# A change to a kernel

A Trainium2 kernel in raw Bass. Each change is traced through the code before it is run; then its result is given, and at the end why.

## The inputs

From the reference program:

~~~python
D_MODEL = 1024
BATCH = 1
SEQ = 1024
DEPTH = 2
DEC_BATCH = 8
DEC_SEQ = 1
PAST_LEN = 8192
PAGE_SIZE = 128
N_MIXERS = 2
N_S5_LAYERS = (DEPTH + 1) // 2
N_CONV_LAYERS = DEPTH // 2
S5_WIDTH = D_MODEL
S5_GROUP_CH = 16
S5_GROUPS = S5_WIDTH // S5_GROUP_CH
S5_STATE = 64
D_CONV = D_MODEL
CONV_W = 3
D_FF = 2816
ALPHA = (2.0 * DEPTH) ** 0.25
BETA = (8.0 * DEPTH) ** -0.25
LN_EPS = 1e-5
kernel_name = "hybrid_s5_shortconv_convffn_decode_step"
~~~

The reference program's inputs, by name, type and shape:

~~~text
x_prompt: float32 [1, 1024, 1024]
x_sample: float32 [8, 1, 1024]
c_prompt: float32 [1, 1024]
c_sample: float32 [8, 1024]
state_s5_re: float32 [1, 8, 64, 64]
state_s5_im: float32 [1, 8, 64, 64]
state_conv: float32 [1, 8, 2, 1024]
state_ffn: float32 [2, 8, 2, 5632]
w_ada: float32 [1024, 12288]
b_ada: float32 [12288]
s5_w_in: float32 [1, 1024, 1024]
s5_lam_re: float32 [1, 64, 64]
s5_lam_im: float32 [1, 64, 64]
s5_log_dt: float32 [1, 64]
s5_b_re: float32 [1, 64, 64, 16]
s5_b_im: float32 [1, 64, 64, 16]
s5_c_re: float32 [1, 64, 16, 64]
s5_c_im: float32 [1, 64, 16, 64]
s5_d: float32 [1, 1024]
s5_w_glu: float32 [1, 1024, 2048]
sc_w_in: float32 [1, 1024, 3072]
sc_conv_w: float32 [1, 3, 1024]
sc_w_out: float32 [1, 1024, 1024]
ffn_w_up: float32 [2, 1024, 5632]
ffn_conv_w: float32 [2, 3, 5632]
ffn_conv_b: float32 [2, 5632]
ffn_w_down: float32 [2, 2816, 1024]
ln_g: float32 [2, 2, 1024]
ln_b: float32 [2, 2, 1024]
~~~

## The kernel

This version passes the check below. Parts that the changes do not touch are left out, as marked.

~~~python
import math
from contextlib import ExitStack
import numpy as np
import concourse.bass as bass
from concourse import mybir
F32 = mybir.dt.float32
F32R = mybir.dt.float32r
I32 = mybir.dt.int32
ALU = mybir.AluOpType
ACT = mybir.ActivationFunctionType
D = 1024
KC = 8
SEQ = 1024
NS = 8
NT = SEQ + NS
TH = NT // 3
PT2 = SEQ - 2 * TH
DFF = 2816
FC = DFF // 128
# ... lines 20 to 24 left out
NCH = SEQ // L
ALPHA = 4.0 ** 0.25
EPS = 1e-5
U_S5, U_GLU, U_UP, U_SC = 8, 16, 4, 6
NU = U_S5 + U_GLU + 2 * (FC * 2 + FC) + 8 * 3 + 8
UP_GLU = U_S5
UP_F0 = UP_GLU + U_GLU
UP_SC = UP_F0 + 2 * FC
UP_F1 = UP_SC + 24
N_GLU = U_S5
N_F0 = N_GLU + U_GLU
N_SC = N_F0 + 3 * FC
N_F1 = N_SC + 32
D_F0, D_SC = 0, 24 * (FC // 2)
D_F1 = D_SC + 24 * 4
C_F0, C_SC, C_F1 = 0, FC, FC + 8
PK = 1024 + 1152 + 1024 + 256 + 256
PK_WT, PK_CA, PK_ROT, PK_BD, PK_CD = 0, 1024, 2176, 3200, 3456
KPH = 9
def bc(ap, shape):
    return ap.to_broadcast(shape)
def trunk_kernel(nc, xT, cT, wada, bada, wstream, lam, bT, cS, dT, h0T, ident, eye16, pmask, lnp,
                 cwf, cwc, stf, stc, yT, sfin, ssm, fb, fs1, cb, cs1):
    ctx = ExitStack()
    with ctx:
        def sem(name):
            return ctx.enter_context(nc.semaphore(name))
        def sb(name, shape, dt=F32, stack=ctx):
            return stack.enter_context(nc.sbuf_tensor(name, shape, dt))
        pack_dram = nc.dram_tensor("s5_pack", (KC, 128, PK), F32, kind="Internal").ap()
        k0_dram = nc.dram_tensor("s5_k0", (KC, 128, 128), F32, kind="Internal").ap()
        HH = sb("HH", [128, KC, NT], F32R)
        HL = sb("HL", [128, KC, NT], F32R)
        RAW = sb("RAW", [128, 2, 1024])
        WH = sb("WH", [128, 4, 1024], F32R)
        WL = sb("WL", [128, 4, 1024], F32R)
        MOD = sb("MOD", [128, 96, 9])
        BADA = sb("BADA", [128, 96])
        SC = sb("SC", [128, KC, 9])
# ... lines 64 to 69 stand in the diff
        STC = sb("STC", [128, KC, 2, NS])
        CB = sb("CB", [128, KC, 10])
        early = ExitStack()
        UALL = sb("UALL", [128, KC, NT], F32, early)
# ... lines 74 to 86 left out
        CR = sb("CR", [128, 2, NP_, GC], F32, ea)
# ... lines 88 to 101 left out
        PKB = sb("PKB", [128, PK], F32, eb)
# ... lines 103 to 105 left out
        TQ = sb("TQ", [128, 4, 4, NCH], F32, eb)
        GS = sb("GS", [128, 2, 4, NCH + 1], F32, eb)
        TT = sb("TT", [128, 8, 128], F32, eb)
        UM = sb("UM", [128, 4, NS], F32, eb)
        SQ_ = sb("SQ_", [128, 8, 4 * NS], F32, eb)
        YT = UTOK[:, :, :, :].rearrange("p a b c -> p (a b c)").rearrange("p (s n) -> p s n", s=L)
# ... lines 112 to 117 stand in the diff
        CWF = sb("CWF", [128, FC, 2, 4])
        STF = sb("STF", [128, FC * 2, 2, NS])
        FB = sb("FB", [128, FC * 2, 10])
        FSA = sb("FSA", [128, KC, NS])
        SMP = sb("SMP", [128, 2, KC, NS])
        U0, U1 = ROWS[:, 0, :], ROWS[:, 1, :]
        T0, T1 = ROWS[:, 2, 0:NT], ROWS[:, 3, 0:NT]
        rows_flat = ROWS[:, :, :].rearrange("p a b -> p (a b)")
        LSQ = rows_flat[:, 0:KC * TH].rearrange("p (k t) -> p k t", k=KC)
        LT = rows_flat[:, KC * TH:KC * TH + 4 * TH].rearrange("p (k t) -> p k t", k=4)
        BK = [ctx.enter_context(nc.psum_tensor(f"bank{i}", [128, 512], F32)) for i in range(8)]
# ... lines 129 to 137 left out
        s_hi = sem("unit_hi_written")
        s_unit = sem("unit_split")
        s_up = sem("up_bank_done")
        s_ev = sem("up_bank_taken")
        s_down = sem("down_bank_done")
        s_dev = sem("down_bank_taken")
        s_h = sem("h_ready")
# ... lines 145 to 162 left out
        s_wtl = sem("wt_loaded")
# ... lines 164 to 186 left out
        s_g2 = sem("hidden_chunk_ready")
        s_xr = sem("residual_ready")
        s_mean = sem("mean_done")
# ... lines 190 to 200 stand in the diff
        N_CST = 15
        block = ctx.enter_context(nc.Block())
        @block.sync
        def _(sp):
# ... lines 205 to 209 left out
            def load_unit(n, slot):
                sp.wait_ge(s_unit, n - 1)
                sp.dma_start(RAW[:, slot, :], wstream[bass.ds(n, 1), :, :].rearrange("a p n -> p (a n)"))\
                    .then_inc(s_raw[slot], 16)
            def load_ada(blk, slot, first=False):
                if not first:
                    sp.wait_ge(s_ada, blk - 3)
                sp.dma_start(ADA[:, slot, :], wada[bass.ds(blk, 1), :, :].rearrange("a p n -> p (a n)"))\
                    .then_inc(s_adain[slot], 16)
# ... lines 219 to 243 left out
            sp.wait_ge(s_pk, 16 * KC)
            sp.wait_ge(s_ones, 3)
# ... lines 246 to 256 stand in the diff
                kd = k0_dram[bass.ds(j, 1), :, :].rearrange("a (g c) n -> c (a g) n", c=GC)
# ... lines 258 to 274 stand in the diff
            sp.wait_ge(s_out, 32)
            sp.dma_start(X[:, :, :], xT).then_inc(s_xl, 16)
            sp.dma_start(CWF[:, :, :, :], cwf[0]).then_inc(s_late, 16)
            sp.dma_start(STF[:, :, :, :], stf[0]).then_inc(s_late, 16)
            with sp.Fori(0, 4) as a:
                for b in range(4):
                    load_ada(80 + 4 * a + b, b)
                    load_unit(12 + 4 * a + b, b % 2)
# ... lines 283 to 298 stand in the diff
                pool.wait_ge(s_raw[slot % 2], 8 * (n - slot % 2) + 16)
                pool.tensor_tensor(WH[:, slot, :], RAW[:, slot % 2, :], bc(ZERO[:, :], [128, 1024]), ALU.add).then_inc(s_hi, 1)
                pool.wait_ge(s_hi, n + 1)
                pool.tensor_tensor(WL[:, slot, :], RAW[:, slot % 2, :], WH[:, slot, :].bitcast(F32), ALU.subtract)\
                    .then_inc(s_unit, 1)
            R = PKA[:, PK_ROT:PK_ROT + 1024].rearrange("p (a b c) -> p a b c", a=2, b=4)
# ... lines 305 to 307 left out
            def rotations(j, first):
                if not first:
                    pool.wait_ge(s_pk, 16 * j)
                for lv in range(7):
# ... lines 312 to 320 left out
                    last = pool.tensor_tensor(R[:, 1, :, m:2 * m], t[2], t[3], ALU.add)
                    if lv < 6:
                        pool.drain()
                last.then_inc(s_rtab, 1)
# ... lines 325 to 328 left out
            pool.wait_ge(s_up, 3)
            split_unit(4, 0)
            for j in range(1, KC):
                rotations(j, False)
                pool.wait_ge(s_up, 3 * (j + 1))
# ... lines 334 to 338 left out
            with pool.Fori(0, 3) as a:
                for b in range(4):
                    pool.wait_ge(s_up, 3 * (4 * a + b) + 3 * 9)
                    split_unit(12 + 4 * a + b, b)
            def users():
                out = [(s_up, 3 * (n + 1)) for n in range(N_F0)]
                def phase(up, dn, groups, ups):
                    seq, u, g = [], up, 0
                    def ups_(k):
                        nonlocal u
                        for _ in range(k):
                            u += 1
                            seq.append((s_up, 3 * u))
                    ups_(ups)
                    for g in range(1, groups):
                        ups_(ups)
                        seq.extend([(s_down, dn + 24 * g)] * 2)
                    seq.extend([(s_down, dn + 24 * groups)] * 2)
                    return seq
                out += phase(UP_F0, D_F0, FC // 2, 4)
                out += phase(UP_SC, D_SC, 4, 6)
# ... lines 360 to 363 left out
            def straight(lo, hi):
                for n in range(lo, hi):
                    pool.wait_ge(*used[n - 4])
                    split_unit(n, n % 4)
            def looped(lo, count):
                with pool.Fori(0, count) as a:
                    for q in range(12):
                        s, v = used[lo + q - 4]
                        step = 24 if s is s_up else 48
# ... lines 373 to 381 stand in the diff
        def _(pe):
            pe.wait_ge(s_cst, 16 * N_CST)
            pe.wait_ge(s_silu, 1)
            pe.wait_ge(s_ones, 1)
            def ada_block(blk, slot, bank, col, inst):
                pe.wait_ge(s_adain[slot], 16 * inst)
                for k in range(KC):
# ... lines 389 to 400 stand in the diff
                    for k in range(KC):
                        wh = WH[:, slot, 128 * k:128 * (k + 1)]
                        wl = WL[:, slot, 128 * k:128 * (k + 1)]
                        hh, hl = HH[:, k, TH * t:TH * (t + 1)], HL[:, k, TH * t:TH * (t + 1)]
                        pe.matmul(o, wh, hh, start=k == 0, stop=False)
# ... lines 406 to 427 stand in the diff
            def s5_param(j):
                pe.wait_ge(s_w, j + 1)
# ... lines 430 to 448 left out
            for n in range(KC):
                up_unit(n, n % 4, n, wait_bank=n >= 2)
# ... lines 451 to 454 left out
            def s5_inputs(j, ada, first=False):
# ... lines 456 to 474 left out
                pe.wait_ge(s_wtl, 32 * (j + 1))
# ... lines 476 to 522 left out
            def scan_step(j, first):
                pe.wait_ge(s_adaev, j + 1)
                s5_inputs(j + 1, j, first)
                s5_outputs(j)
                s5_toeplitz(j + 1)
# ... lines 528 to 537 left out
            with pe.Fori(0, 4) as a:
                for q in range(4):
# ... lines 540 to 563 stand in the diff
                        for h in range(2):
                            for q in range(up_n):
                                off = up_n + per * h + q
                                up_unit(n0 + off + 2 * per * a, (n0 + off) % 4, u0 + up_n * (h + 1) + q + 2 * up_n * a)
                            off = 2 * up_n + per * h
                            down_pair(n0 + off + 2 * per * a, (n0 + off) % 4, d0 + 24 * h + 48 * a,
                                      c0 + 2 * h + 2 + 4 * a, 2 * h)
                else:
                    for i in range(groups - 1):
                        for q in range(up_n):
                            off = up_n + per * i + q
                            up_unit(n0 + off, (n0 + off) % 4, u0 + up_n * (i + 1) + q)
                        off = 2 * up_n + per * i
# ... lines 577 to 591 stand in the diff
            act.activation(SC[:, :, :], SC[:, :, :], ACT.Silu).then_inc(s_silu, 1)
            act.wait_ge(s_adaev, 1)
            for k in range(KC):
                act.wait_ge(s_xin, 16 * (k + 1))
                act.activation(HH[:, k, 0:SEQ], XSA[:, 0:SEQ], ACT.Identity, bias=MOD[:, k, 0:1],
                               scale=LC[:, 0, k:k + 1]).then_inc(s_hx, 1)
            def take_u(n, par):
                for t in range(3):
                    act.wait_ge(s_up, 3 * n + t + 1)
                    act.activation(UALL[:, n, TH * t:TH * (t + 1)],
                                   BK[3 * par + t][:, 0:TH], ACT.Copy).then_inc(s_ev, 1)
            def take_params(j):
# ... lines 604 to 610 left out
                act.activation(PKA[:, PK_BD:PK_BD + 256], BK[7][:, 0:256], ACT.Copy).then_inc(s_bdtev, 1)
# ... lines 612 to 614 left out
            def s5_stage(j, first):
                act.activation(UF[:, :, :], UALL[:, bass.ds(j, 1), 0:SEQ].rearrange("p a (n s) -> p (a s) n", s=L),
                               ACT.Copy).then_inc(s_uf, 1)
                for h in range(2):
                    act.wait_ge(s_tok, 2 * j + h + 1)
                    act.activation(UTOK[:, :, 4 * h:4 * h + 4, :].rearrange("p g s c -> p s g c"),
                                   BK[4 + h][:, :].rearrange("p (s g c) -> p s g c", s=4, g=8), ACT.Copy).then_inc(s_tokev, 1)
# ... lines 622 to 647 left out
            def glu_rows(n, first):
                if not first:
                    act.wait_ge(s_row, n)
                for t in range(3):
                    act.wait_ge(s_up, 3 * UP_GLU + 6 * n + t + 1)
                    act.activation(T0[:, TH * t:TH * (t + 1)], BK[t][:, 0:TH], ACT.Copy).then_inc(s_ev, 1)
                for t in range(3):
                    act.wait_ge(s_up, 3 * UP_GLU + 6 * n + 3 + t + 1)
                    act.activation(T1[:, TH * t:TH * (t + 1)], BK[3 + t][:, 0:TH], ACT.Sigmoid).then_inc(s_ev, 1)
            glu_rows(0, True)
# ... lines 658 to 685 stand in the diff
                            act.activation(FB[:, bass.ds(row, 1), :].rearrange("p a b -> p (a b)"), b[:, TH - 10:TH], ACT.Copy)
                        act.activation(Tr[:, TH * t:TH * (t + 1)], b[:, 0:TH], ACT.Identity,
                                       bias=cwr[:, bass.ds(row, 1), 3:4].rearrange("p a b -> p (a b)"),
                                       scale=cwr[:, bass.ds(row, 1), 2:3].rearrange("p a b -> p (a b)")).then_inc(s_ev, 1)
            def ffn_gelu(c_all, slot, c_gelu):
                act.wait_ge(s_conv, c_gelu)
                act.activation(T1, T1, ACT.Gelu_apprx_tanh).then_inc(s_gelu, 1)
# ... lines 693 to 703 stand in the diff
            def short_conv(u0, c0):
                for c in range(8):
                    act.wait_ge(s_g2, c0 + c)
# ... lines 707 to 713 stand in the diff
                    act.wait_ge(s_prod, c0 + c + 1)
                    act.activation(GH[:, c % 4, :], T0, ACT.Copy).then_inc(s_ghi, 1)
            layer_norm(0, False)
            act.wait_ge(s_late, 32)
            act.wait_ge(s_h, 3)
            ffn(UP_F0, C_F0, 0)
            layer_norm(1, False)
            act.wait_ge(s_h, 6)
# ... lines 722 to 729 left out
            act.wait_ge(s_h, 9)
# ... lines 731 to 733 left out
        def _(dve):
            ts, tt, stt = dve.tensor_scalar, dve.tensor_tensor, dve.scalar_tensor_tensor
            fence = dve.drain
            M, A, S_ = ALU.mult, ALU.add, ALU.subtract
# ... lines 738 to 864 left out
            def take_ada(wait, bank, blk0, n):
                dve.wait_ge(s_ada, wait)
                tt(MOD[:, bass.ds(blk0, n), :], BK[bank][:, 0:9 * n].rearrange("p (a b) -> p a b", a=n),
                   bc(BADA[:, bass.ds(blk0, n)].unsqueeze(2), [128, n, 9]), A).then_inc(s_adaev, 1)
# ... lines 869 to 871 left out
            ts(LC[:, 0, :], MOD[:, 8:16, 0], 1.0, None, A).then_inc(s_adaev, 1)
            fence()
            for k in range(KC):
# ... lines 875 to 884 left out
                tt(HL[:, k, :], XT[:, :], HH[:, k, :].bitcast(F32), S_).then_inc(s_xfree, 1)
            def s5_params(j, first):
# ... lines 887 to 922 left out
                CD = PKA[:, PK_CD:PK_CD + 256].rearrange("p (x a b c) -> p x a b c", x=2, a=4, b=2)
                for g2 in range(2):
                    rows = slice(64 * g2, 64 * (g2 + 1))
                    for pl in range(2):
                        dve.tensor_copy(BD[rows, pl, :, g2, :], BB[rows, pl, prs, :])
                        last = ts(CD[rows, pl, :, g2, :], CR[rows, pl, prs, :], 1.0 - 2 * pl, None, M)
                last.then_inc(s_bd, 1)
# ... lines 930 to 933 left out
                stt(KR[:, 0:GC], E16[:, :], DSK[:, bass.ds(j, 1)], BK[6][:, 0:GC], M, A).then_inc(s_kr, 1)
# ... lines 935 to 937 left out
            def masked_u(j, first):
                if not first:
                    dve.wait_ge(s_bu, j)
                tt(UM[:, :, :], PM[:, :, :], bc(UALL[:, bass.ds(j, 1), SEQ:NT], [128, 4, NS]), M).then_inc(s_um, 1)
            def s5_states(j, first):
                dve.wait_ge(s_e, j + 1)
                dve.wait_ge(s_rl, 16 * (j + 1))
                RC = PKB[:, PK_ROT:PK_ROT + 512].rearrange("p (a b) -> p a b", a=4)
                RS = PKB[:, PK_ROT + 512:PK_ROT + 1024].rearrange("p (a b) -> p a b", a=4)
# ... lines 947 to 951 left out
                tt(v[2], EI, RC, M).then_inc(s_rot, 1)
                fence()
                tt(v[0], v[0], v[1], A)
                tt(v[2], v[2], v[3], S_)
                fence()
                for p in range(4):
                    for pl in range(2):
# ... lines 959 to 964 stand in the diff
                if not first:
                    dve.wait_ge(s_y, j)
                tt(GS[:, 0, :, 1:NCH + 1], v[0], v[2], S_)
# ... lines 968 to 987 left out
                tt(SSM[:, 1, prs, :], BK[6][:, 32:64].rearrange("p (a b) -> p a b", a=4), w[2], A).then_inc(s_g, 1)
            def s5_split(j):
                dve.wait_ge(s_y, j + 1)
                w = SQ_[:, 4, :].rearrange("p (a b) -> p a b", a=4)
                tt(w, BK[7][:, 128:160].rearrange("p (a b) -> p a b", a=4), PM[:, :, :], M)
                fence()
                dve.tensor_reduce(SQ_[:, 5, 0:8], w.rearrange("p a b -> p b a"), mybir.AxisListType.X, A)
                fence()
                us = UALL[:, bass.ds(j, 1), SEQ:NT].rearrange("p a b -> p (a b)")
                stt(SQ_[:, 6, 0:8], us, DSK[:, bass.ds(j, 1)], SQ_[:, 5, 0:8], M, A).then_inc(s_ysd, 1)
                lv = HL[:, bass.ds(j, 1), 0:SEQ].rearrange("p a (n s) -> p (a s) n", s=L)
                hv = HH[:, bass.ds(j, 1), 0:SEQ].rearrange("p a (n s) -> p (a s) n", s=L).bitcast(F32)
                for h in range(2):
                    dve.wait_ge(s_hhy, 2 * j + h + 1)
                    tt(lv[:, 4 * h:4 * h + 4, :], BK[4 + h][:, :].rearrange("p (s n) -> p s n", s=4), hv[:, 4 * h:4 * h + 4, :], S_)
                dve.wait_ge(s_ysg, j + 1)
                hs = HH[:, bass.ds(j, 1), SEQ:NT].rearrange("p a b -> p (a b)")
                ls = HL[:, bass.ds(j, 1), SEQ:NT].rearrange("p a b -> p (a b)")
                dve.tensor_copy(hs, SQ_[:, 6, 8:16])
                fence()
# ... lines 1008 to 1024 stand in the diff
                xn = X[:, bass.ds(n, 1), :].rearrange("p a b -> p (a b)")
                gm = MOD[:, bass.ds(16 + n, 1), :].rearrange("p a b -> p (a b)")
                ts(xn, xn, ALPHA, None, M)
# ... lines 1028 to 1033 left out
                tt(xn[:, SEQ:NT], xn[:, SEQ:NT], T1[:, SEQ:NT], A).then_inc(s_row, 1)
            take_ada(96, 6, 80, 16)
            dve.memset(FSA[:, 0:4, :], 0.0).then_inc(s_dev, 2)
            dve.memset(FSA[:, 4:8, :], 0.0).then_inc(s_xr, 1)
            def ln_constants(li, last):
                g, b = LNP[:, li, 0, :], LNP[:, li, 1, :]
                al = 1.0 if last else ALPHA
                fence()
                ts(LC[:, 2, :], g, al, None, M)
                ts(LC[:, 3, :], b, al, None, M)
                if not last:
                    sh, sc = (MOD[:, 8 * (3 * li + 3) + 8 * i:8 * (3 * li + 3) + 8 * (i + 1), 0] for i in range(2))
                    stt(LC[:, 0, :], sc, 1.0, g, A, M)
                    stt(LC[:, 1, :], sc, 1.0, b, A, M)
# ... lines 1048 to 1125 stand in the diff
            def ffn_work(cc, u0, c0, gel0, slot):
                cwr = CWF[:, :, :, :].rearrange("p a b c -> p (a b) c")
                for vg in range(2):
                    Tr, Ur = (T0, U0) if vg == 0 else (T1, U1)
# ... lines 1130 to 1132 left out
                    dve.wait_ge(s_ev, 3 * (u0 + 1 + vg) + 6 * cc)
# ... lines 1134 to 1136 left out
                    stt(Tr[:, SEQ:NT], st[0], cw[0], Tr[:, SEQ:NT], M, A)
                    last = stt(Tr[:, 0:SEQ], Ur[:, 0:SEQ], cw[0], Tr[:, 0:SEQ], M, A)
                last.then_inc(s_conv, 1)
# ... lines 1140 to 1155 stand in the diff
                    tt(U0[:, 2:2 + NT], U0[:, 2:2 + NT], U1[:, 2:2 + NT], M)
                    fence()
                    w0, w1, w2 = (CWC[:, c, i:i + 1] for i in range(3))
                    dve.tensor_copy(CB[:, c, :], U0[:, NT + 2 - 10:NT + 2])
# ... lines 1160 to 1165 left out
                    stt(T0[:, 0:SEQ], U0[:, 0:SEQ], w0, T0[:, 0:SEQ], M, A)
                    fence()
                    tt(T0, T0, T1, M).then_inc(s_prod, 1)
# ... lines 1169 to 1189 stand in the diff
def _up_units(w):
    return w.reshape(KC, 128, -1, 128).transpose(2, 1, 0, 3).reshape(-1, 128, 1024)
def _down_units(w):
    return w.reshape(-1, 128, 1024)
def _phase(ups, downs, up_n):
    groups = len(downs) // 2
# ... lines 1196 to 1204 left out
def kernel(**inputs):
# ... lines 1206 to 1208 left out
    ffn = []
# ... lines 1210 to 1274 left out
~~~

## The check

Each version is built for the chip and then run in the instruction-level simulator with its race detector on. The run must end, and the outputs must be finite and agree with the reference within bounds. A version can fail by a data race, a semaphore race, a deadlock, NaN or inf, wrong values, a read of memory that it has not written, or a refusal by the build. The simulator fills memory that was never written with NaN and refuses most reads of bytes that still belong to an earlier tile.

## Change 1, to the kernel above

~~~diff
--- before.py
+++ after.py
@@ -64,6 +64,7 @@
         IDN = sb("IDN", [128, 128])
         ONES = sb("ONES", [128, 128])
         ZERO = sb("ZERO", [128, 1])
+        EPST = sb("EPST", [128, 1])
         LNP = sb("LNP", [128, 4, 2, KC])
         LC = sb("LC", [128, 4, KC])
         CWC = sb("CWC", [128, KC, 3])
@@ -112,6 +113,10 @@
         eb.close()
         early.close()
         X = sb("X", [128, KC, NT])
+        eh = ExitStack()
+        HBUF = sb("HBUF", [128, 2, KC, TH], F32, eh)
+        HB = [HBUF[:, 0], HBUF[:, 1]]
+        eh.close()
         GH = sb("GH", [128, 4, NT], F32R)
         GL = sb("GL", [128, 4, NT], F32R)
         ROWS = sb("ROWS", [128, 4, NT + 2])
@@ -190,11 +195,11 @@
         s_cent = sem("centered")
         s_sq = sem("squares_ready")
         s_var = sem("variance_done")
-        s_ve = sem("variance_taken")
         s_sd = sem("deviation_ready")
         s_xn = sem("normalized")
-        s_hh = sem("h_hi_written")
-        s_y2 = sem("output_third_ready")
+        s_hh = sem("h_half_modulated")
+        s_xup = sem("alpha_x_ready")
+        s_y2 = sem("output_chunk_ready")
         s_st = sem("state_loaded")
         s_out = sem("outputs_stored")
         s_fout = sem("ffn_state_stored")
@@ -246,11 +251,15 @@
             def load_pack(j, at, n, s):
                 sp.dma_start(PKB[:, at:at + n],
                              pack_dram[bass.ds(j, 1), :, at:at + n].rearrange("a p n -> p (a n)")).then_inc(s, 16)
+            def ada_half(j, h):
+                for b in range(4 * h, 4 * h + 4):
+                    load_ada(16 + 8 * j + b, b % 4)
             def s5_loads(j, first):
                 if not first:
                     sp.wait_ge(s_e, j)
+                load_pack(j, PK_WT, 1024, s_wtl)
+                if not first:
                     sp.wait_ge(s_bu, j)
-                load_pack(j, PK_WT, 1024, s_wtl)
                 load_pack(j, PK_BD, 256, s_wtl)
                 if not first:
                     sp.wait_ge(s_tu, j)
@@ -258,17 +267,18 @@
                 for s in range(L):
                     sp.dma_start(TT[GC * s:GC * (s + 1), :, GC * s:128], kd[:, :, 0:128 - GC * s]).then_inc(s_tl, 16)
                 if not first:
+                    ada_half(j - 1, 1)
                     sp.wait_ge(s_g, j)
                 load_pack(j, PK_ROT, 1024, s_rl)
+                ada_half(j, 0)
                 if not first:
                     sp.wait_ge(s_y, j)
                 load_pack(j, PK_CA, 1152, s_cal)
                 load_pack(j, PK_CD, 256, s_cal)
-                for b in range(8):
-                    load_ada(16 + 8 * j + b, b % 4)
             s5_loads(0, True)
             with sp.Fori(1, KC) as j:
                 s5_loads(j, False)
+            ada_half(KC - 1, 1)
             sp.wait_ge(s_hl, KC)
             sp.dma_start(sfin, SFIN[:, :, :]).then_inc(s_out, 16)
             sp.dma_start(ssm, SSM[:, :, :, :]).then_inc(s_out, 16)
@@ -283,16 +293,19 @@
             with sp.Fori(14, NU // 2) as a:
                 for b in range(2):
                     load_unit(2 * a + b, b)
-            sp.wait_ge(s_y2, 3)
-            sp.dma_start(yT, X[:, :, :]).then_inc(s_out, 16)
+            sp.wait_ge(s_y2, 1)
             sp.dma_start(cb, CB[:, :, :]).then_inc(s_out, 16)
             sp.dma_start(cs1, STC[:, :, 1, :]).then_inc(s_out, 16)
             sp.dma_start(fb[1], FB[:, :, :]).then_inc(s_out, 16)
             sp.dma_start(fs1[1], STF[:, :, 1, :]).then_inc(s_out, 16)
-            sp.wait_ge(s_out, 16 * 7)
+            for t in range(3):
+                sp.wait_ge(s_y2, KC * (t + 1))
+                sp.dma_start(yT[:, :, TH * t:TH * (t + 1)], X[:, :, TH * t:TH * (t + 1)]).then_inc(s_out, 16)
+            sp.wait_ge(s_out, 16 * 9)
         @block.gpsimd
         def _(pool):
             pool.memset(ZERO[:, :], 0.0)
+            pool.memset(EPST[:, :], EPS)
             pool.memset(ONES[:, :], 1.0 / D).then_inc(s_ones, 1)
             pool.drain()
             def split_unit(n, slot):
@@ -373,9 +386,22 @@
                         assert used[lo + q - 4 + 12 * (count - 1)] == (s, v + step * (count - 1))
                         pool.wait_ge(s, v + step * a)
                         split_unit(lo + q + 12 * a, (lo + q) % 4)
-            straight(N_F0, N_F0 + 12)
+            def residual(li):
+                for t in range(3):
+                    pool.wait_ge(s_h, 3 * li + t + 1)
+                    for k in range(KC):
+                        xk = X[:, k, TH * t:TH * (t + 1)]
+                        m = pool.tensor_scalar(xk, xk, LC[:, 2, k:k + 1], LC[:, 3, k:k + 1], ALU.mult, ALU.add)
+                m.then_inc(s_xup, 1)
+            straight(N_F0, N_F0 + 4)
+            residual(0)
+            straight(N_F0 + 4, N_F0 + 12)
             looped(N_F0 + 12, 4)
-            straight(N_F0 + 60, N_F1 + 12)
+            straight(N_F0 + 60, N_SC + 4)
+            residual(1)
+            straight(N_SC + 4, N_F1 + 4)
+            residual(2)
+            straight(N_F1 + 4, N_F1 + 12)
             looped(N_F1 + 12, 4)
             straight(N_F1 + 60, NU)
         @block.tensor
@@ -389,12 +415,10 @@
                     m = pe.matmul(BK[bank][:, bass.ds(col, 9)], ADA[:, slot, 128 * k:128 * (k + 1)], SC[:, k, :],
                                   start=k == 0, stop=k == KC - 1)
                 m.then_inc(s_ada, 1)
-            def up_unit(n, slot, u, wait_bank=True, h_from=None):
+            def up_unit(n, slot, u, wait_bank=True):
                 pe.wait_ge(s_unit, n + 1)
                 par = slot % 2
                 for t in range(3):
-                    if h_from is not None:
-                        pe.wait_ge(s_h, h_from + t)
                     if wait_bank:
                         pe.wait_ge(s_ev, 3 * u + t - 5)
                     o = BK[3 * par + t][:, 0:TH]
@@ -406,22 +430,6 @@
                         pe.matmul(o, wh, hl, start=False, stop=False)
                         m = pe.matmul(o, wl, hh, start=False, stop=k == KC - 1)
                     m.then_inc(s_up, 1)
-            def down_pair(n, slot, d, chunks_ready, g0):
-                pe.wait_ge(s_unit, n + 2)
-                pe.wait_ge(s_g2, chunks_ready)
-                for t in range(3):
-                    for o in range(KC):
-                        i = KC * t + o
-                        pe.wait_ge(s_dev, d + i + 1)
-                        out = BK[6 + i % 2][:, 0:TH]
-                        for q in range(2):
-                            sl = (slot + q) % 4
-                            wh, wl = WH[:, sl, 128 * o:128 * (o + 1)], WL[:, sl, 128 * o:128 * (o + 1)]
-                            gh, gl = GH[:, g0 + q, TH * t:TH * (t + 1)], GL[:, g0 + q, TH * t:TH * (t + 1)]
-                            pe.matmul(out, wh, gh, start=q == 0, stop=False)
-                            pe.matmul(out, wh, gl, start=False, stop=False)
-                            m = pe.matmul(out, wl, gh, start=False, stop=q == 1)
-                        m.then_inc(s_down, 1)
             with pe.Fori(0, 4) as g:
                 for b in range(4):
                     ada_block(4 * g + b, b, 7, 36 * g + 9 * b, g + 1)
@@ -540,24 +548,73 @@
                     n = N_GLU + 4 * a + q
                     up_unit(n, q, UP_GLU + 4 * a + q)
                     ada_block(None, q, 6, 36 * a + 9 * q, 21 + a)
-            def layer_norm_sums(li, up_done, dev=None):
+            def down_third(slot, d, g0, t):
+                for o in range(KC):
+                    i = KC * t + o
+                    pe.wait_ge(s_dev, d + i + 1)
+                    out = BK[6 + i % 2][:, 0:TH]
+                    for q in range(2):
+                        sl = (slot + q) % 4
+                        wh, wl = WH[:, sl, 128 * o:128 * (o + 1)], WL[:, sl, 128 * o:128 * (o + 1)]
+                        gh, gl = GH[:, g0 + q, TH * t:TH * (t + 1)], GL[:, g0 + q, TH * t:TH * (t + 1)]
+                        pe.matmul(out, wh, gh, start=q == 0, stop=False)
+                        pe.matmul(out, wh, gl, start=False, stop=False)
+                        m = pe.matmul(out, wl, gh, start=False, stop=q == 1)
+                    m.then_inc(s_down, 1)
+            def down_pair(n, slot, d, chunks_ready, g0):
+                pe.wait_ge(s_unit, n + 2)
+                pe.wait_ge(s_g2, chunks_ready)
+                for t in range(3):
+                    down_third(slot, d, g0, t)
+            def mean(li, t, dev):
+                if dev is None or t == 2:
+                    pe.wait_ge(s_xr, li + 1)
+                else:
+                    pe.wait_ge(s_dev, dev + KC * (t + 1) + 2)
+                for k in range(KC):
+                    m = pe.matmul(BK[t][:, 0:TH], ONES[:, :], X[:, k, TH * t:TH * (t + 1)], start=k == 0, stop=k == KC - 1)
+                m.then_inc(s_mean, 1)
+            def variance(li, t):
+                pe.wait_ge(s_sq, 3 * li + t + 1)
+                for k in range(KC):
+                    m = pe.matmul(BK[3 + t][:, 0:TH], ONES[:, :], LSQ[:, k, :], start=k == 0, stop=k == KC - 1)
+                m.then_inc(s_var, 1)
+            def layer_norm_sums(li, up_done, pair=None):
+                dev = None
+                if pair is not None:
+                    n, slot, dev, chunks_ready, g0 = pair
+                    pe.wait_ge(s_unit, n + 2)
+                    pe.wait_ge(s_g2, chunks_ready)
+                    down_third(slot, dev, g0, 0)
+                    down_third(slot, dev, g0, 1)
                 pe.wait_ge(s_ev, 3 * up_done)
+                mean(li, 0, dev)
+                if pair is not None:
+                    down_third(slot, dev, g0, 2)
+                mean(li, 1, dev)
+                variance(li, 0)
+                mean(li, 2, dev)
+                variance(li, 1)
+                variance(li, 2)
+            def first_two(n0, u0, h_from):
+                pe.wait_ge(s_unit, n0 + 2)
                 for t in range(3):
-                    if dev is None or t == 2:
-                        pe.wait_ge(s_xr, li + 1)
-                    else:
-                        pe.wait_ge(s_dev, dev - 24 + KC * (t + 1) + 2)
-                    for k in range(KC):
-                        m = pe.matmul(BK[t][:, 0:TH], ONES[:, :], X[:, k, TH * t:TH * (t + 1)], start=k == 0, stop=k == KC - 1)
-                    m.then_inc(s_mean, 1)
-                for t in range(3):
-                    pe.wait_ge(s_sq, 3 * li + t + 1)
-                    for k in range(KC):
-                        m = pe.matmul(BK[3 + t][:, 0:TH], ONES[:, :], LSQ[:, k, :], start=k == 0, stop=k == KC - 1)
-                    m.then_inc(s_var, 1)
+                    pe.wait_ge(s_h, h_from + t)
+                    for q in range(2):
+                        slot = (n0 + q) % 4
+                        o = BK[3 * q + t][:, 0:TH]
+                        for k in range(KC):
+                            wh = WH[:, slot, 128 * k:128 * (k + 1)]
+                            wl = WL[:, slot, 128 * k:128 * (k + 1)]
+                            hh, hl = HH[:, k, TH * t:TH * (t + 1)], HL[:, k, TH * t:TH * (t + 1)]
+                            pe.matmul(o, wh, hh, start=k == 0, stop=False)
+                            pe.matmul(o, wh, hl, start=False, stop=False)
+                            m = pe.matmul(o, wl, hh, start=False, stop=k == KC - 1)
+                        m.then_inc(s_up, 1)
             def hidden_phase(n0, u0, d0, c0, up_n, groups, h_from):
-                for q in range(up_n):
-                    up_unit(n0 + q, (n0 + q) % 4, u0 + q, h_from=h_from if q == 0 else None)
+                first_two(n0, u0, h_from)
+                for q in range(2, up_n):
+                    up_unit(n0 + q, (n0 + q) % 4, u0 + q)
                 per = up_n + 2
                 if up_n == 4:
                     with pe.Fori(0, (groups - 1) // 2) as a:
@@ -577,15 +634,15 @@
                         down_pair(n0 + off, (n0 + off) % 4, d0 + 24 * i, c0 + 2 * i + 2, 2 * (i % 2))
                 last = groups - 1
                 off = up_n + per * last
-                down_pair(n0 + off, (n0 + off) % 4, d0 + 24 * last, c0 + 2 * groups, 2 * (last % 2))
+                return n0 + off, (n0 + off) % 4, d0 + 24 * last, c0 + 2 * groups, 2 * (last % 2)
             pe.wait_ge(s_adaev, KC + 2)
             layer_norm_sums(0, UP_F0)
-            hidden_phase(N_F0, UP_F0, D_F0, C_F0, 4, FC // 2, 1)
-            layer_norm_sums(1, UP_SC, D_SC)
-            hidden_phase(N_SC, UP_SC, D_SC, C_SC, 6, 4, 4)
-            layer_norm_sums(2, UP_F1, D_F1)
-            hidden_phase(N_F1, UP_F1, D_F1, C_F1, 4, FC // 2, 7)
-            layer_norm_sums(3, UP_F1 + 2 * FC, D_F1 + 24 * (FC // 2))
+            last_pair = hidden_phase(N_F0, UP_F0, D_F0, C_F0, 4, FC // 2, 1)
+            layer_norm_sums(1, UP_SC, last_pair)
+            last_pair = hidden_phase(N_SC, UP_SC, D_SC, C_SC, 6, 4, 4)
+            layer_norm_sums(2, UP_F1, last_pair)
+            last_pair = hidden_phase(N_F1, UP_F1, D_F1, C_F1, 4, FC // 2, 7)
+            layer_norm_sums(3, UP_F1 + 2 * FC, last_pair)
         @block.scalar
         def _(act):
             act.wait_ge(s_cst, 16 * N_CST)
@@ -658,28 +715,45 @@
             with act.Fori(1, KC) as n:
                 glu_rows(n, False)
             def layer_norm(li, last):
-                for t in range(3):
+                def squares(t):
                     act.wait_ge(s_cent, 3 * li + t + 1)
                     if t:
                         act.wait_ge(s_var, 3 * li + t)
                     act.activation(LSQ, X[:, :, TH * t:TH * (t + 1)], ACT.Square).then_inc(s_sq, 1)
-                for t in range(3):
-                    act.wait_ge(s_ve, 3 * li + t + 1)
-                    act.activation(LT[:, 1, :], LT[:, 0, :], ACT.Sqrt).then_inc(s_sd, 1)
+                def deviation(t):
+                    if t:
+                        act.wait_ge(s_xn, 3 * li + t)
+                    act.wait_ge(s_var, 3 * li + t + 1)
+                    act.activation(LT[:, 1, :], BK[3 + t][:, 0:TH], ACT.Sqrt, bias=EPST[:, :]).then_inc(s_sd, 1)
+                def modulate(t):
                     act.wait_ge(s_xn, 3 * li + t + 1)
-                    w = TH if t < 2 else PT2
-                    if not last:
-                        for k in range(KC):
-                            act.activation(HH[:, k, TH * t:TH * t + w], X[:, k, TH * t:TH * t + w], ACT.Identity,
-                                           bias=LC[:, 1, k:k + 1], scale=LC[:, 0, k:k + 1]).then_inc(s_hh, 1)
-            def ffn_rows(c, u, rows_done):
+                    if t == 2 and not last:
+                        act.wait_ge(s_h, 3 * li + 1)
+                    for k in range(KC):
+                        xk = X[:, k, TH * t:TH * (t + 1)]
+                        if last:
+                            act.activation(xk, xk, ACT.Identity, bias=LC[:, 3, k:k + 1], scale=LC[:, 2, k:k + 1]).then_inc(s_y2, 1)
+                        else:
+                            m = act.activation(HB[t % 2][:, k, :], xk, ACT.Identity, bias=LC[:, 1, k:k + 1], scale=LC[:, 0, k:k + 1])
+                            if k % 4 == 3:
+                                m.then_inc(s_hh, 1)
+                squares(0)
+                squares(1)
+                deviation(0)
+                modulate(0)
+                squares(2)
+                deviation(1)
+                modulate(1)
+                deviation(2)
+                modulate(2)
+            def ffn_rows(c, u, rows_done, first):
                 act.wait_ge(s_g2, rows_done)
                 for vg in range(2):
                     Tr, Ur = (T0, U0) if vg == 0 else (T1, U1)
                     row = 2 * c + vg
                     cwr = CWF[:, :, :, :].rearrange("p a b c -> p (a b) c")
                     for t in range(3):
-                        act.wait_ge(s_up, 3 * (u + vg) + t + 1)
+                        act.wait_ge(s_up, 3 * u + 2 * t + vg + 1 if first else 3 * (u + vg) + t + 1)
                         b = BK[3 * vg + t]
                         act.activation(Ur[:, 2 + TH * t:2 + TH * (t + 1)], b[:, 0:TH], ACT.Copy)
                         if t == 2:
@@ -693,11 +767,11 @@
                 act.wait_ge(s_prod, c_all)
                 act.activation(GH[:, slot, :], T0, ACT.Copy).then_inc(s_ghi, 1)
             def ffn(u0, c0, gel0):
-                def one(slot, c):
-                    ffn_rows(c, u0 + 2 * c, c0 + c)
+                def one(slot, c, first=False):
+                    ffn_rows(c, u0 + 2 * c, c0 + c, first)
                     ffn_gelu(c0 + c + 1, slot, gel0 + c + 1)
                 for c in range(2):
-                    one(c, c)
+                    one(c, c, first=c == 0)
                 with act.Fori(0, 5) as a:
                     for h in range(4):
                         one((2 + h) % 4, 4 * a + 2 + h)
@@ -707,7 +781,7 @@
                     for q in range(3):
                         u = u0 + 3 * c + q
                         for t in range(3):
-                            act.wait_ge(s_up, 3 * u + t + 1)
+                            act.wait_ge(s_up, 3 * u0 + 2 * t + q + 1 if c == 0 and q < 2 else 3 * u + t + 1)
                             dst = (T1[:, TH * t:TH * (t + 1)], U0[:, 2 + TH * t:2 + TH * (t + 1)],
                                    U1[:, 2 + TH * t:2 + TH * (t + 1)])[q]
                             act.activation(dst, BK[3 * (u % 2) + t][:, 0:TH], ACT.Copy).then_inc(s_ev, 1)
@@ -959,6 +1033,10 @@
                         dve.tensor_tensor_scan(TQ[:, 2 * pl + 1, p, :], bc(RHO[:, bass.ds(4 * j + p, 1)], [128, NCH]),
                                                TQ[:, 2 * pl, p, :], 0.0, M, A)
                 fence()
+            def s5_states_out(j, first):
+                RC = PKB[:, PK_ROT:PK_ROT + 512].rearrange("p (a b) -> p a b", a=4)
+                RS = PKB[:, PK_ROT + 512:PK_ROT + 1024].rearrange("p (a b) -> p a b", a=4)
+                v = [TQ[:, i] for i in range(4)]
                 tt(v[0], v[1], RC, M)
                 tt(v[2], v[3], RS, M)
                 fence()
@@ -1008,17 +1086,20 @@
                 tt(ls, SQ_[:, 6, 8:16], hs.bitcast(F32), S_).then_inc(s_hl, 1)
             dve.wait_ge(s_ones, 3)
             masked_u(0, True)
+            s5_states(0, True)
+            s5_states_out(0, True)
             masked_u(1, False)
-            s5_states(0, True)
             take_ada(24, 7, 16, 8)
-            s5_split(0)
+            def scan_step(j, more):
+                s5_states(j, False)
+                s5_split(j - 1)
+                s5_states_out(j, False)
+                if more:
+                    masked_u(j + 1, False)
+                take_ada(24 + 8 * j, 7, 16 + 8 * j, 8)
             with dve.Fori(1, KC - 1) as j:
-                masked_u(j + 1, False)
-                s5_states(j, False)
-                take_ada(24 + 8 * j, 7, 16 + 8 * j, 8)
-                s5_split(j)
-            s5_states(KC - 1, False)
-            take_ada(80, 7, 72, 8)
+                scan_step(j, True)
+            scan_step(KC - 1, False)
             s5_split(KC - 1)
             dve.wait_ge(s_xl, 16)
             with dve.Fori(0, KC) as n:
@@ -1048,78 +1129,84 @@
                     fence()
                     tt(LC[:, 1, :], LC[:, 1, :], sh, A)
                 fence()
-            def layer_norm(li, last):
-                ln_constants(li, last)
+            def take_third(d, gsec, t):
+                w = TH if t < 2 else PT2
+                for o in range(KC):
+                    i = KC * t + o
+                    b = BK[6 + i % 2]
+                    dve.wait_ge(s_down, d + i + 1)
+                    if t == 2:
+                        tt(FSA[:, o, :], FSA[:, o, :], b[:, PT2:TH], A)
+                    xo = X[:, o, TH * t:TH * t + w]
+                    stt(xo, b[:, 0:w], MOD[:, gsec + o, 0:1], xo, M, A).then_inc(s_dev, 1)
+            def take_down(d, gsec):
                 for t in range(3):
-                    c = slice(TH * t, TH * (t + 1))
+                    take_third(d, gsec, t)
+            def end_down(gsec):
+                fence()
+                tt(FSA[:, :, :], FSA[:, :, :], MOD[:, gsec:gsec + 8, 1:9], M)
+                fence()
+                tt(X[:, :, SEQ:NT], X[:, :, SEQ:NT], FSA[:, :, :], A)
+                fence()
+                dve.memset(FSA[:, :, :], 0.0).then_inc(s_xr, 1)
+            def layer_norm(li, last, d=None, gsec=None):
+                cols = [slice(TH * t, TH * (t + 1)) for t in range(3)]
+                def center(t):
                     dve.wait_ge(s_mean, 3 * li + t + 1)
-                    tt(X[:, :, c], X[:, :, c], bc(BK[t][:, 0:TH].unsqueeze(1), [128, KC, TH]), S_).then_inc(s_cent, 1)
-                for t in range(3):
-                    c = slice(TH * t, TH * (t + 1))
-                    dve.wait_ge(s_var, 3 * li + t + 1)
-                    ts(LT[:, 0, :], BK[3 + t][:, 0:TH], EPS, None, A).then_inc(s_ve, 1)
+                    tt(X[:, :, cols[t]], X[:, :, cols[t]], bc(BK[t][:, 0:TH].unsqueeze(1), [128, KC, TH]), S_).then_inc(s_cent, 1)
+                def scale(t):
                     dve.wait_ge(s_sd, 3 * li + t + 1)
                     dve.reciprocal(LT[:, 2, :], LT[:, 1, :])
                     fence()
-                    tt(LT[:, 3, 0:TH], LT[:, 2, :], LT[:, 2, :], M)
+                    stt(LT[:, 3, :], LT[:, 2, :], -0.5, LT[:, 2, :], M, M)
                     fence()
-                    tt(LT[:, 3, 0:TH], LT[:, 3, 0:TH], LT[:, 0, :], M)
+                    stt(LT[:, 3, :], BK[3 + t][:, 0:TH], EPS, LT[:, 3, :], A, M)
                     fence()
-                    ts(LT[:, 3, 0:TH], LT[:, 3, 0:TH], -0.5, 1.5, M, A)
+                    stt(LT[:, 2, :], LT[:, 3, :], 1.5, LT[:, 2, :], A, M)
                     fence()
-                    tt(LT[:, 2, :], LT[:, 2, :], LT[:, 3, 0:TH], M)
-                    fence()
-                    tt(X[:, :, c], X[:, :, c], bc(LT[:, 2:3, :], [128, KC, TH]), M).then_inc(s_xn, 1)
-                    dve.wait_ge(s_xn, 3 * li + t + 1)
-                    w = TH if t < 2 else PT2
-                    for k in range(KC):
-                        xk = X[:, k, TH * t:TH * t + w]
-                        if not last:
-                            tm = LT[:, 2 + k % 2, 0:w]
-                            ts(tm, xk, LC[:, 0, k:k + 1], LC[:, 1, k:k + 1], M, A)
-                            fence()
-                            dve.wait_ge(s_hh, KC * (3 * li + t) + k + 1)
-                            tt(HL[:, k, TH * t:TH * t + w], tm, HH[:, k, TH * t:TH * t + w].bitcast(F32), S_)
-                        done = ts(xk, xk, LC[:, 2, k:k + 1], LC[:, 3, k:k + 1], M, A)
+                    tt(X[:, :, cols[t]], X[:, :, cols[t]], bc(LT[:, 2:3, :], [128, KC, TH]), M).then_inc(s_xn, 1)
+                def split(t):
+                    hb = HB[t % 2]
                     if t == 2:
                         xs = X[:, :, SEQ:NT]
                         gb = [bc(LNP[:, li, i, :].unsqueeze(2), [128, KC, NS]) for i in range(2)]
+                        o = 8 * (3 * li + 3)
+                        fence()
                         tt(SMP[:, 0], xs, gb[0], M)
                         fence()
                         tt(SMP[:, 0], SMP[:, 0], gb[1], A)
                         fence()
-                        if not last:
-                            o = 8 * (3 * li + 3)
-                            stt(SMP[:, 1], MOD[:, o + 8:o + 16, 1:9], 1.0, SMP[:, 0], A, M)
-                            fence()
-                            tt(SMP[:, 1], SMP[:, 1], MOD[:, o:o + 8, 1:9], A)
-                            fence()
-                            dve.tensor_copy(HH[:, :, SEQ:NT], SMP[:, 1])
-                            fence()
-                            tt(HL[:, :, SEQ:NT], SMP[:, 1], HH[:, :, SEQ:NT].bitcast(F32), S_)
-                        ts(xs, SMP[:, 0], 1.0 if last else ALPHA, None, M)
+                        stt(SMP[:, 1], MOD[:, o + 8:o + 16, 1:9], 1.0, SMP[:, 0], A, M)
                         fence()
+                        dve.wait_ge(s_hh, 2 * (3 * li + t) + 2)
+                        tt(hb[:, :, PT2:TH], SMP[:, 1], MOD[:, o:o + 8, 1:9], A)
+                        fence()
+                    for h in range(2):
+                        dve.wait_ge(s_hh, 2 * (3 * li + t) + h + 1)
+                        dve.tensor_copy(HH[:, 4 * h:4 * h + 4, cols[t]], hb[:, 4 * h:4 * h + 4, :])
+                    fence()
+                    if t == 2:
                         dve.memset(U0[:, 0:2], 0.0)
-                        done = dve.memset(U1[:, 0:2], 0.0)
-                    done.then_inc(s_y2 if last else s_h, 1)
-            def take_down(d, gsec):
-                for t in range(3):
-                    w = TH if t < 2 else PT2
-                    for o in range(KC):
-                        i = KC * t + o
-                        b = BK[6 + i % 2]
-                        dve.wait_ge(s_down, d + i + 1)
-                        if t == 2:
-                            tt(FSA[:, o, :], FSA[:, o, :], b[:, PT2:TH], A)
-                        xo = X[:, o, TH * t:TH * t + w]
-                        stt(xo, b[:, 0:w], MOD[:, gsec + o, 0:1], xo, M, A).then_inc(s_dev, 1)
-            def end_down(gsec):
-                fence()
-                tt(FSA[:, :, :], FSA[:, :, :], MOD[:, gsec:gsec + 8, 1:9], M)
-                fence()
-                tt(X[:, :, SEQ:NT], X[:, :, SEQ:NT], FSA[:, :, :], A)
-                fence()
-                dve.memset(FSA[:, :, :], 0.0).then_inc(s_xr, 1)
+                        dve.memset(U1[:, 0:2], 0.0)
+                    tt(HL[:, :, cols[t]], hb, HH[:, :, cols[t]].bitcast(F32), S_).then_inc(s_h, 1)
+                if d is not None:
+                    take_third(d, gsec, 0)
+                    take_third(d, gsec, 1)
+                center(0)
+                if d is not None:
+                    take_third(d, gsec, 2)
+                    end_down(gsec)
+                center(1)
+                ln_constants(li, last)
+                scale(0)
+                center(2)
+                if not last:
+                    split(0)
+                scale(1)
+                scale(2)
+                if not last:
+                    split(1)
+                    split(2)
             def hidden_split(c_all, slot):
                 dve.wait_ge(s_ghi, c_all)
                 tt(GL[:, slot, :], T0, GH[:, slot, :].bitcast(F32), S_).then_inc(s_g2, 1)
@@ -1140,16 +1227,15 @@
                 dve.wait_ge(s_gelu, gel0 + 1 + cc)
                 tt(T0, T0, T1, M).then_inc(s_prod, 1)
                 hidden_split(c0 + 1 + cc, slot)
-            def ffn(u0, c0, d0, gel0, gsec):
+            def ffn(u0, c0, d0, gel0, gsec, xup):
                 for c in range(2):
                     ffn_work(c, u0, c0, gel0, c)
+                dve.wait_ge(s_xup, xup)
                 with dve.Fori(0, 5) as a:
                     for h in range(2):
                         ffn_work(4 * a + 2 + 2 * h, u0, c0, gel0, (2 + 2 * h) % 4)
                         take_down(d0 + 48 * a + 24 * h, gsec)
                         ffn_work(4 * a + 3 + 2 * h, u0, c0, gel0, (3 + 2 * h) % 4)
-                take_down(d0 + 240, gsec)
-                end_down(gsec)
             def short_conv(u0, c0, d0, gsec):
                 def work(c):
                     dve.wait_ge(s_ev, 3 * (u0 + 3 * c + 3))
@@ -1169,21 +1255,20 @@
                     hidden_split(c0 + 1 + c, c % 4)
                 work(0)
                 work(1)
+                dve.wait_ge(s_xup, 2)
                 for i in range(1, 4):
                     work(2 * i)
                     take_down(d0 + 24 * (i - 1), gsec)
                     work(2 * i + 1)
-                take_down(d0 + 72, gsec)
-                end_down(gsec)
             layer_norm(0, False)
             dve.wait_ge(s_late, 32)
-            ffn(UP_F0, C_F0, D_F0, 0, 40)
-            layer_norm(1, False)
+            ffn(UP_F0, C_F0, D_F0, 0, 40, 1)
+            layer_norm(1, False, D_F0 + 24 * (FC // 2 - 1), 40)
             short_conv(UP_SC, C_SC, D_SC, 64)
-            layer_norm(2, False)
+            layer_norm(2, False, D_SC + 72, 64)
             dve.wait_ge(s_late, 64)
-            ffn(UP_F1, C_F1, D_F1, FC, 88)
-            layer_norm(3, True)
+            ffn(UP_F1, C_F1, D_F1, FC, 88, 3)
+            layer_norm(3, True, D_F1 + 24 * (FC // 2 - 1), 88)
 def _features(a):
     a = np.moveaxis(a, -1, 0)
     return np.ascontiguousarray(np.moveaxis(a.reshape((-1, 128) + a.shape[1:]), 0, 1))
~~~

### Trace

1. Hunks in order.
- `EPST` [128,1] added.
- `HBUF` [128,2,8,344] opened and closed before `GH`.
- `s_ve` removed, `s_xup` added.
- SP: ada loads in halves, `PK_WT` load ahead of the `s_bu` wait.
- SP: `yT` stored in three DMAs, `s_out` total 144.
- Pool: `EPST` memset; `residual` on `X`, `LC`, `s_h`, `s_xup`.
- PE: `h_from` leaves `up_unit`; `down_third`, `mean`, `variance`; `first_two` on BK0-5, `WH`, `WL`, `s_up`; last pair moves into `layer_norm_sums`.
- ACT: new `layer_norm` order, Sqrt from PSUM, writes `HB`; new `s_up` waits for chunk 0.
- DVE: `s5_states_out` split off, scan reordered.
- DVE: `center`, `scale`, `split`; waits on `s_xup`.

2. Constants. TH = 344, PT2 = 336, FC = 22. N_F0 = UP_F0 = 24, UP_SC = 68, N_SC = 90, N_F1 = 122, UP_F1 = 92. Each n0 is even, so bank `3*q+t` in `first_two` equals the old `3*par+t`.

3. `HBUF` aliasing. It takes 22016 bytes per partition and is freed, so it may cover `GH` (16512 bytes) and 5504 bytes of `GL`. Can `modulate(0)` overwrite them while PE still reads the last pair? It waits `s_xn` 3li+1 from `scale(0)`, which DVE issues after `take_third(d, gsec, 2)` has waited `s_down` d+24. ACT writes all 344 columns of `HB` before DVE reads them behind `s_hh`. `GH` is rewritten only after `s_prod`, which follows `split(2)`. Closed on both sides.

4. Layer-norm chain, li = 1, d = 240.
- PE runs thirds 0 and 1, `mean(0)` at `s_dev` 250, third 2, `mean(1)` at 258, `variance(0)`, `mean(2)` at `s_xr` 2.
- `s_dev` starts at 2, so 250 means eight banks taken.
- ACT `squares(1)` needs `s_cent` 5 and `s_var` 4; `squares(2)` needs `s_cent` 6, and `center(2)` precedes `scale(1)` on DVE.
- `modulate(2)` reuses `HB[0]` behind `s_h` 4 from `split(0)`.
- `split(1)` waits `s_hh` 9, 10; six increments per norm give 6+3 and 6+4.
No cycle appears. The removed `s_ve` wait covered `LT[:, 0]`, which Sqrt no longer reads; `act.wait_ge(s_xn, 3 * li + t)` protects `LT[:, 1]`.

5. Banks. BK[3+t] is read by ACT, then by DVE behind `s_sd`. `first_two` writes BK[t] and BK[3+t] behind `s_h` t+1, raised after `center(t)` and `scale(t)`. Each new DVE instruction has at most one PSUM input. The Pool operands `X` and `LC` are in SBUF, both scalars fp32. `scale` computes r·(1.5 − 0.5·r²·(v+EPS)), the old formula.

6. `residual`. It rewrites third t of `X` behind `s_h`, which follows ACT's read (through `s_hh`) and DVE's read of `xs`. The sample columns get ALPHA·(g·x+b), as before. The first `take_down` and the next `ln_constants` lie behind `dve.wait_ge(s_xup, ...)`. Only the last of 24 instructions increments; the Trainium skill, "TensorE: Matmul & The Clock Gate", states that GPSIMD is strict FIFO per Q7 core, and each core keeps its own partitions. `EPST` is covered the same way by the `s_ones` increment. Units 24 to 27 are split before Pool blocks on `s_h`, so PE is not starved.

7. New meaning of `s_up`. In `first_two(24, 24, 1)` the loop is t outer, q inner:
- t0 q0 → 73, t0 q1 → 74
- t1 q0 → 75, t1 q1 → 76
- t2 q0 → 77, t2 q1 → 78
ACT's waits `3*u + 2*t + vg + 1` give 73, 75, 77 and 74, 76, 78, matching. Unit 26 waits `s_ev` 73+t, ACT's release of BK[t]; that holds too.

8. The other reader of `s_up` is Pool. `users()` is not in the diff: `u += 1; seq.append((s_up, 3 * u))` makes `used[24] = (s_up, 75)`. `straight(N_F0 + 4, ...)` at n = 28 does `pool.wait_ge(*used[24])`, then `split_unit(28, 0)` writes `WH[:, 0, :]` and `WL[:, 0, :]`. In the old order 75 meant all three thirds of unit 24 were done. By step 7, PE now reads slot 0 again at t2 q0, which raises 77. Does another wait close the gap?
- `residual(0)` waits `s_h` 1..3; `s_h` 3 is the very wait that releases PE into t = 2, so it places Pool beside those matmuls, not after them.
- `s_raw` for unit 28 depends on `sp.wait_ge(s_unit, 27)`, a Pool increment, and on ada waits from the GLU stage.
- `s_hi` is Pool's own.
Lines 360 to 363 are left out, but they are unchanged from a version without `first_two`. The write of slot 0 and the 24 matmuls of t2 q0 that read it are unordered. `used[25] = (s_up, 78)` is still exact, so only the first unit of each phase is exposed.

9. Later phases. Unit 94 waits `used[90] = (s_up, 207)` while slot 2 is read until 209. Unit 126 waits `used[122] = (s_up, 279)` while slot 2 is read until 281. The same fault recurs twice.

10. Scan stage. `ada_half(j - 1, 1)` stands before the waits `s_g` j and `s_y` j; its slots are freed by `s_ada` blk−3, raised by blocks of the first half, loaded one trip earlier. `ada_half(7, 1)` ends at block 79, so all blocks 16..79 are loaded. `s5_split(j - 1)` waits `s_y` j, the same value as `s5_states_out(j)`. The PE bodies that decide the use of `PK_WT` and BK4-7 are left out; the printed lines show no cycle.

11. Outputs. `s_y2` counts 8 per third, waits 8, 16, 24. `s_out` receives 2 + 4 + 3 = 9 DMAs, 144. The early stores of `FB`, `CB`, `STC`, `STF` wait `s_y2` 1, which follows the last FFN. Space grows by `EPST` only, since `HBUF` is released.

12. Weighing. The allocation, operands, counts and norm chain close. The missing order in step 8 holds on every schedule and is met at unit 28, right after the first layer norm. The time spent in `residual` may hide an actual overlap and keep values right, but no semaphore orders the accesses, so the race detector is expected to report Pool's write of `WH` slot 0 against PE's read. An earlier fault in the unprinted scan lines is possible but unsupported.

Verdict before the run: it fails with a data race (chance of passing: 10 in 100).

### Result

The version failed with a data race.

~~~text
RaceCondition: Single-core race (core 0)
WRITE(WH) without proper synchronization with prior op READ(WH) which is PE instruction #3330, but this WRITE is only synchronized with PE instructions through #3304.
Prior Instruction I-3734 :  PE Matmult out=[dt.float32@bank2_set:[[512, 128], [1, 344]]] in=[dt.float32r@HL_set+688:[[8256, 128], [1, 344]], dt.float32r@WH_set:[[4096, 128], [1, 128]]] start_tensor_calc=False stop_tensor_calc=False tile_size=(128, 128) tile_position=(0, 0) 
Current Instruction I-1124 :  PL TensorTensor wait:S[raw_unit_loaded0]>=240 out=[dt.float32r@WH_set:[[4096, 128], [1, 1024]]] in=[dt.float32@RAW_set:[[2048, 128], [1, 1024]], dt.float32@ZERO_set:[[1, 128], [0, 1024]]] op=AluOpType.add  update:S[unit_hi_written]++1
~~~

## Trying a fix

Step 8 found it, and step 9 its two recurrences. The Pool write waits raw_unit_loaded0 >= 240, so n = 28, slot 0. The unordered PE read, #3330, has bank2 and HL+688: t = 2, q = 0. Each phase's first `users()` entry must name that group's count.

~~~diff
--- before.py
+++ after.py
@@ -364,4 +364,5 @@
                             seq.append((s_up, 3 * u))
                     ups_(ups)
+                    seq[0] = (s_up, 3 * up + 5)
                     for g in range(1, groups):
                         ups_(ups)
~~~

The first entries become 77, 209 and 281, each raised by the last matmul that reads the phase's first unit. The second entries, 78, 210 and 282, stay exact. Both `looped` ranges start past these entries, so their assertions keep their values. No deadlock is added: units through 27 are split already, and PE reaches 77 without unit 28. The remaining risk is a later fault hidden so far, in the `HB` aliasing or in `residual`. Chance of passing: 86 in 100.

The patched version passed the check.

The run confirms that 77, 209 and 281 order each refill of a phase's first slot behind its last read, and that no later fault stops the check; the patched version was not run on a chip. This cures the fault and adds no surplus order. It gives up only the refill's overlap with the unfinished reads. No other printed place needs the same mend. The `HBUF` overlay and the reordered scan passed with the rest, but no run tested them alone.

## Why change 1 failed

The rule comes from the code: a slot may be refilled only behind its last reader. Where a counting wait gives that order, it must name a count reached no earlier than the one that this reader raises. Before the change `up_unit` ended a unit's three thirds before the next unit began, so `3 * u` was the last reader's count and protected `split_unit`. A chip is exposed too: the Trainium skill, "Trainium Architecture — The Big Picture", states that engines synchronize only through semaphores, so unit 28 could replace weights in use; whether timing hides it was not run.

The trace in hindsight. Step 8 decided it, on the counts of step 7, and both hold. The two recurrences of step 9 recount correctly; no message showed them, and the patched version removes them with the same line, since `phase` builds the waits of each phase. Steps 8 and 9, and the count 281 of the try, rested on left-out lines that likely build `used`, step 10 on left-out PE bodies, and step 3 left it open that `HBUF` overlays `GH` and part of `GL`. The pass settles the doubt about the scan lines for the simulator, not for the chip.

To carry over. When a change interleaves the work that increments a counting semaphore, list what each count now means and test every wait on that semaphore, including wait tables outside the diff such as the one that frees a weight slot for refill.
